# A change to a kernel

A Trainium2 kernel in raw Bass. Each change is traced through the code before it is run; then its result is given, and at the end why.

## The inputs

From the reference program:

~~~python
D_MODEL = 2048
BATCH = 1
SEQ = 256
DEPTH = 1
DEC_BATCH = 8
DEC_SEQ = 4
PAST_LEN = 2048
PAGE_SIZE = 128
N_MIXERS = 4
D_MIX = D_MODEL
D_GROUP = D_MIX // N_MIXERS
N_SUB = 4
D_SUB = D_GROUP // N_SUB
N_PROJ = 8
CONV_A_W = 31
POOL_WINDOWS = (2, 4, 8, 16)
POOL_BUF = max(POOL_WINDOWS) - 1
SCONV_W = 3
CHUNK = 128
D_FF = int(math.ceil(D_MODEL * 8 / 3 / 256) * 256)
EPS = 1e-6
kernel_name = "hybrid_conv_pool_sconv_sgu_decoder_step"
_drawn_inputs = setup_inputs
def setup_inputs(seed: int = 0) -> dict:
    key = jax.random.key(seed)
    ks = jax.random.split(key, 32)
    f32 = jnp.float32
    nrm = lambda k, shape, s: jax.random.normal(k, shape, f32) * s
    return {
        "x_prompt": nrm(ks[0], (BATCH, SEQ, D_MODEL), 1.0),
        "x_sample": nrm(ks[1], (DEC_BATCH, DEC_SEQ, D_MODEL), 1.0),
        "state_conv_a": nrm(ks[2], (DEPTH, DEC_BATCH, CONV_A_W - 1, D_GROUP), 0.5),
        "state_pool": nrm(ks[3], (DEPTH, DEC_BATCH, POOL_BUF, D_GROUP), 1.0),
        "state_sconv": nrm(ks[4], (DEPTH, DEC_BATCH, SCONV_W - 1, D_GROUP), 0.5),
        "norm_mix_g": 1.0 + nrm(ks[5], (DEPTH, D_MODEL), 0.05),
        "w_in": nrm(ks[6], (DEPTH, D_MODEL, N_PROJ * D_GROUP), D_MODEL ** -0.5),
        "conv_a_w": nrm(ks[7], (DEPTH, CONV_A_W, D_GROUP), CONV_A_W ** -0.5),
        "conv_a_b": nrm(ks[8], (DEPTH, D_GROUP), 0.02),
        "ln_a_g": 1.0 + nrm(ks[9], (DEPTH, D_GROUP), 0.05),
        "ln_a_b": nrm(ks[10], (DEPTH, D_GROUP), 0.02),
        "pool_w": nrm(ks[11], (DEPTH, N_SUB, D_SUB, D_SUB), D_SUB ** -0.5),
        "pool_scale": 1.0 + nrm(ks[12], (DEPTH, D_GROUP), 0.1),
        "sconv_w": nrm(ks[13], (DEPTH, SCONV_W, D_GROUP), SCONV_W ** -0.5),
        "sgu_ln_g": 1.0 + nrm(ks[14], (DEPTH, D_GROUP), 0.05),
        "sgu_ln_b": nrm(ks[15], (DEPTH, D_GROUP), 0.02),
        "sgu_w": nrm(ks[16], (DEPTH, N_SUB, CHUNK, CHUNK), CHUNK ** -0.5),
        "sgu_b": 1.0 + nrm(ks[17], (DEPTH, N_SUB, CHUNK), 0.05),
        "out_norm_g": 1.0 + nrm(ks[18], (DEPTH, D_MIX), 0.05),
        "w_out": nrm(ks[19], (DEPTH, D_MIX, D_MODEL), D_MIX ** -0.5),
        "norm_ffn_g": 1.0 + nrm(ks[20], (DEPTH, D_MODEL), 0.05),
        "w_gate": nrm(ks[21], (DEPTH, D_MODEL, D_FF), D_MODEL ** -0.5),
        "w_up": nrm(ks[22], (DEPTH, D_MODEL, D_FF), D_MODEL ** -0.5),
        "w_down": nrm(ks[23], (DEPTH, D_FF, D_MODEL), D_FF ** -0.5),
        "final_norm_g": 1.0 + nrm(ks[24], (D_MODEL,), 0.05),
    }
def setup_inputs(seed=0):
    import zlib
    import numpy as np
    out = dict(_drawn_inputs(seed))
    spreads = {}
    factors = {'conv_a_b': 3.422, 'ln_a_b': 7.105, 'sgu_ln_b': 2.856, 'sgu_b': 4.098}
    for name, (base, spread) in spreads.items():
        noise = np.random.default_rng([zlib.crc32(name.encode()), seed]).standard_normal(out[name].shape)
        drawn = base * np.exp(spread * noise) if base else spread * noise
        out[name] = __import__('jax').numpy.asarray(drawn.astype(out[name].dtype))
    for name, factor in factors.items():
        out[name] = (out[name] * factor).astype(out[name].dtype)
    return out
~~~

## The kernel

This version passes the check below. Parts that the changes do not touch are left out, as marked.

~~~python
from contextlib import ExitStack
import concourse.bass as bass
from concourse import mybir
from concourse.alu_op_type import AluOpType as ALU
ACT = mybir.ActivationFunctionType
F32 = mybir.dt.float32
F32R = mybir.dt.float32r
P = 128
D = 2048
KD = D // P
SEQ = 256
NB, NS = 8, 4
T = SEQ + NB * NS
GRP = 512
NG = GRP // P
F = 5632
NF = F // GRP
CW = 31
PW = 15
SW = 3
EPS = 1e-6
TK = 2
TILE = TK * GRP
RING = 4
BANKS = 6
XQ = 8
AHEAD = RING - 1
GA, GS = CW - 1 + SEQ, CW - 1 + NS
PA, PS = PW + SEQ, PW + NS
CA, CS = SW - 1 + SEQ, SW - 1 + NS
GL, PL, CL = GA + NB * GS, PA + NB * PS, CA + NB * CS
A_VAL, A_GATE, POOL, C_H, C_B, C_C, D_U, D_V = range(8)
STRIPS = [A_GATE, A_VAL, POOL, D_V, D_U, C_H, C_C, C_B]
MIX_A, MIX_B, MIX_C, MIX_D = range(4)
OUT_ORDER = [MIX_B, MIX_D, MIX_A, MIX_C]
PER = D // (TK * P)
T_IN = 0
T_OUT = T_IN + len(STRIPS) * PER
T_G0 = T_OUT + (D // GRP) * PER
T_U0 = T_G0 + PER
T_LOOP = T_U0 + PER
PER_DN = GRP // (TK * P)
BODY = 2 * PER + (D // GRP) * PER_DN
T_END = T_LOOP + (NF - 1) * BODY
TILES = T_END + (D // GRP) * PER_DN
S_OUT = len(STRIPS)
S_G0 = S_OUT + D // GRP
S_U0 = S_G0 + 1
S_LOOP = S_U0 + 1
S_BODY = 2 + D // GRP
S_END = S_LOOP + (NF - 1) * S_BODY
S_ALL = S_END + D // GRP
assert XQ == PER
assert S_BODY * NG % BANKS == 0 and BODY % RING == 0
VECS = [("norm_mix_g", KD), ("conv_a_b", NG), ("ln_a_g", NG), ("ln_a_b", NG), ("pool_scale", NG),
        ("sgu_ln_g", NG), ("sgu_ln_b", NG), ("out_norm_g", KD), ("norm_ffn_g", KD), ("final_norm_g", KD),
        ("sconv_w", SW * NG), ("conv_a_w", CW * NG)]
VROW, NV = {}, 0
for _name, _rows in VECS:
    VROW[_name] = NV
    NV += _rows
NORM = {n: i for i, n in enumerate(["s1", "b_rms", "d_var", "d_rms", "a_var", "a_rms", "c_rms", "s2", "s3"])}
TAKEN = {n: ("var_ready", i + 1) for n, i in NORM.items()}
TAKEN.update({"d_mean": ("d_cent", NG), "a_mean": ("a_cent", NG)})
TAKEN.update({f"b{n}": ("b_out", n + 1) for n in range(NG)})
TAKEN.update({f"vt{n}": ("vt_ready", n + 1) for n in range(3)})
TAKEN.update({f"z{n}": ("d_out", n + 1) for n in range(NG)})
MISC = ["s1", "b0", "b1", "b2", "b3", "b_rms", "d_mean", "d_var", "vt0", "vt1", "vt2", "z0", "z1", "z2", "z3",
        "a_mean", "d_rms", "a_var", "a_rms", "c_rms", "s2", "s3"]
MISC_AT = {name: i for i, name in enumerate(MISC)}
TAPS = {16: 2, 17: 2, 18: 2, 19: 2, 20: 2, 21: 2, 22: 2, 28: 2, 29: 2, 30: 1, 37: 1, 40: 2,
        42: 1, 43: 2, 44: 2, 45: 1, 46: 1, 48: 2}
YP = (2 * NG, NG)
WARM = 10
FOLDED = (1, 2)
PARTS = (slice(0, 160), slice(160, T))
CG = 2
VG = NG - 2
assert sum(TAPS.values()) == CW
DR, AM = 50, 49
VAR_AT = {6: "s1", 35: "b_rms", 38: "d_var", DR + 1: "d_rms", AM + 4: "a_var", AM + 11: "a_rms", 66: "c_rms",
          T_G0 + 4: "s2"}
IN_PAIR = ("b_rms", "a_var", "a_rms")
def full_at(strip, n):
    return (NG - 1) * strip + n + 1
def use_of(strip, n):
    return NG * strip + n
def hybrid_step(nc, a, o):
    ctx = ExitStack()
    with ctx:
        def sb(name, cols, dt=F32):
            return ctx.enter_context(nc.sbuf_tensor(name, [P, cols], dt))
        def sem(name):
            return ctx.enter_context(nc.semaphore(name))
        def blocks(t, n=NG):
            return t.rearrange("p (n t) -> p n t", n=n)
# ... lines 97 to 100 left out
        wh, wl = sb("wh", RING * TILE, F32R), sb("wl", RING * TILE, F32R)
        X = blocks(x_sb[:, :], KD)
        XH, XL = blocks(xh_sb[:, :], KD), blocks(xl_sb[:, :], KD)
        MH, ML = blocks(mh_sb[:, :], KD), blocks(ml_sb[:, :], KD)
        NT = NG * T
        T0, T1, T2, T4 = (blocks(sb(f"work{i}", NT)[:, :]) for i in range(4))
        vt = sb("vt", 3 * GRP)[:, :].rearrange("p (c d) -> p c d", c=3)
        g_sb, p_sb, c_sb = sb("g_sb", NG * GL), sb("p_sb", NG * PL), sb("c_sb", NG * CL)
        G, PP, C = blocks(g_sb[:, :]), blocks(p_sb[:, :]), blocks(c_sb[:, :])
        SG = blocks(g_sb[:, 0:NT])
        HU = blocks(p_sb[:, 0:NT])
        sq_sb = sb("sq_sb", NT)
        SQ = blocks(sq_sb[:, :])
        pair = sb("pair", 3 * T)
        V_SUM = blocks(pair[:, 0:2 * T], 2)
        S_A, S_B = pair[:, 0:PL], pair[:, PL:2 * PL]
        norm0 = sb("norm0", 3 * T)
        SETS = [[t[:, i * T:(i + 1) * T] for i in range(3)] for t in (norm0, pair)]
        s_bc = sb("s_bc", T)
        s2_bc = sb("s2_bc", T)
        sum_sq, one_sq = sb("sum_sq", T), sb("one_sq", T)
        prod, prod_s = one_sq[:, 0:SEQ], sum_sq[:, 0:NG * NB * NS]
        ident, ones, ones_d, ones_g = (sb(n, P) for n in ("ident", "ones", "ones_d", "ones_g"))
# ... lines 124 to 130 left out
        WT, BD = blocks(wt[:, :]), blocks(bd[0:NB * NS, :])
        PWV, BROW = blocks(pw[:, :]), blocks(brow[0:1, :])
        def v(name, b):
            return vec[:, VROW[name] + b:VROW[name] + b + 1]
        def tap(k, b):
            return v("conv_a_w", k * NG + b)
        def halves(buf, b, width, first, at, n):
            prompt = buf[:, b, at:at + first]
            sample = buf[:, b, width:].rearrange("p (s r) -> p s r", s=NB)[:, :, at:at + n]
            return prompt, sample
        def g_at(b, k):
            return halves(G, b, GA, SEQ, k, NS)
        def p_at(b, k):
            return halves(PP, b, PA, SEQ, k, NS)
        def c_at(b, k):
            return halves(C, b, CA, SEQ, k, NS)
        def two(t):
            return t[:, 0:SEQ], t[:, SEQ:T].rearrange("p (s r) -> p s r", s=NB)
        def square_of(b):
            return (T1, T2, T4, SQ)[b // NG][:, b % NG, :]
        def last_square(b):
            return (T0, HU, SG, SQ)[b // NG][:, b % NG, :]
        def gained(b):
            return (T1, T2, T4, T0)[b // NG][:, b % NG, :]
        bank = [ctx.enter_context(nc.psum_tensor(f"bank{i}", [P, 512], F32)) for i in range(BANKS + 2)]
# ... lines 156 to 160 left out
        hi_ready, lo_ready, tile_used = sem("hi_ready"), sem("lo_ready"), sem("tile_used")
        banks_full, banks_free = sem("banks_full"), sem("banks_free")
        misc_full, b_out, vt_ready = sem("misc_full"), sem("b_out"), sem("vt_ready")
        x_hi, x_lo, y_hi, y_lo = sem("x_hi"), sem("x_lo"), sem("y_hi"), sem("y_lo")
        const_ready, pads_ready, bd_zero, masked = (sem(n) for n in ("const_ready", "pads_ready", "bd_zero", "masked"))
        sums, pool_chain, dve_chain, act_chain = (sem(n) for n in ("sums", "pool_chain", "dve_chain", "act_chain"))
        var_ready, sd_ready, r_ready = sem("var_ready"), sem("sd_ready"), sem("r_ready")
        gate_sig, glu_ready, conv_done = sem("gate_sig"), sem("glu_ready"), sem("conv_done")
        pin_ready, cin_ready, pooled = sem("pin_ready"), sem("cin_ready"), sem("pooled")
        d_cent, d_unit, vn_ready, d_out = sem("d_cent"), sem("d_unit"), sem("vn_ready"), sem("d_out")
        a_cent, a_unit, a_act, a_out = sem("a_cent"), sem("a_unit"), sem("a_act"), sem("a_out")
        squares, x_squares = sem("squares"), sem("x_squares")
        d_rms_ready, a_rms_ready, sums_dve, x_folded = (sem(n) for n in (
            "d_rms_ready", "a_rms_ready", "sums_dve", "x_folded"))
        halved, quartered = sem("halved"), sem("quartered")
        block_sum, short_done = sem("block_sum"), sem("short_done")
        scaled = [sem(f"scaled{m}") for m in range(4)]
        mix_hi, mix_lo = [sem(f"mix_hi{m}") for m in range(4)], [sem(f"mix_lo{m}") for m in range(4)]
        conv_s_prod, conv_s_done, conv_p_prod, conv_p_done = (sem(n) for n in (
            "conv_s_prod", "conv_s_done", "conv_p_prod", "conv_p_done"))
        ffn_silu, ffn_scaled = sem("ffn_silu"), sem("ffn_scaled")
        ffn_sig, h_hi, h_lo = sem("ffn_sig"), sem("h_hi"), sem("h_lo")
        a_stored, b_stored, v_stored, c_stored = (sem(n) for n in ("a_stored", "b_stored", "v_stored", "c_stored"))
        last_sq, y_ready, y_stored = sem("last_sq"), sem("y_ready"), sem("y_stored")
        y_gained, s_final, y_pool = sem("y_gained"), sem("s_final"), sem("y_pool")
        SEMS = {"b_out": b_out, "vt_ready": vt_ready, "var_ready": var_ready, "d_cent": d_cent, "a_cent": a_cent, "d_out": d_out}
        def w_rows(w, row, col):
            return w[row:row + TK * P, col:col + GRP].rearrange("(k p) n -> p k n", k=TK)
# ... lines 189 to 202 left out
        def loop_source(g, j):
            if j < PER or j >= BODY - PER:
                w, kt = (a["w_gate"], j) if j < PER else (a["w_up"], j - (BODY - PER))
                return w[kt * TK * P:(kt + 1) * TK * P, bass.ds(g * GRP + GRP, GRP)].rearrange("(k p) n -> p k n", k=TK)
            s, kt = divmod(j - PER, PER_DN)
            return w_down_rows(g, kt)[:, :, s * GRP:(s + 1) * GRP]
        def w_down_rows(g, kt):
            return a["w_down"][bass.ds(g * GRP + kt * TK * P, TK * P), :].rearrange("(k p) n -> p k n", k=TK)
        def slot(buf, t):
            return buf[:, (t % RING) * TILE:(t % RING + 1) * TILE]
        class Chain:
            def __init__(self, eng, s):
                self.eng, self.s, self.n = eng, s, 0
            def __call__(self, ins):
                self.n += 1
                ins.then_inc(self.s, 1)
                self.eng.wait_ge(self.s, self.n)
        def misc_bank(name):
            return bank[BANKS + MISC_AT[name] % 2]
        block = ctx.enter_context(nc.Block())
        @block.sync
        def _(sp):
            def load(t, src, lo_count, landed_in):
                if lo_count is not None:
                    sp.wait_ge(lo_ready, lo_count)
                sp.dma_start(slot(raw, t).rearrange("p (k n) -> p k n", k=TK), src).then_inc(raw_landed[landed_in], 16)
            for t in range(T_LOOP):
                if t < XQ:
                    bs = slice(t * TK, (t + 1) * TK)
                    sp.dma_start(X[:, bs, :], a["x"][:, bs, :]).then_inc(x_landed[t], 16)
                if t == 0:
                    for k, landed in ((0, first_landed), (1, raw_landed[0])):
                        sp.dma_start(raw[:, k * GRP:(k + 1) * GRP], tile_source(0)[:, k, :]).then_inc(landed, 16)
                else:
                    load(t, tile_source(t), t - RING + 1 if t >= RING else None, t % RING)
                if t == XQ:
                    sp.dma_start(WT, a["sgu_wt"]).then_inc(sgu_landed, 16)
                    for buf, width, name in ((G, GA, "hist_a"), (PP, PA, "hist_p"), (C, CA, "hist_c")):
                        sp.dma_start(buf[:, :, width:], a[name]).then_inc(hist_landed, 16)
                    sp.dma_start(PWV, a["pool_w"].rearrange("g c d -> c g d")).then_inc(mats_landed, 16)
                    sp.dma_start(brow[0:1, :], a["sgu_b"].rearrange("(u g) i -> u (g i)", u=1)).then_inc(mats_landed, 16)
            with sp.Fori(0, NF - 1) as g:
                for j in range(BODY):
                    t = T_LOOP + j
                    load(t, loop_source(g, j), g * BODY + (t - RING + 1), t % RING)
            for t in range(T_END, TILES):
                load(t, tile_source(t), t - RING + 1, t % RING)
            for i, h in enumerate(PARTS):
                for m in range(YP[i] // NG, KD // NG):
                    sp.wait_ge(y_ready, i * (KD - YP[0]) // NG + m - YP[i] // NG + 1)
                    bs = slice(m * NG, (m + 1) * NG)
                    sp.dma_start(o["y"][:, bs, h], X[:, bs, h]).then_inc(y_stored, 16)
                for m in range(YP[i] // NG):
                    sp.wait_ge(y_pool, i * YP[0] + m * NG + NG)
                    bs = slice(m * NG, (m + 1) * NG)
                    sp.dma_start(o["y"][:, bs, h], X[:, bs, h]).then_inc(y_stored, 16)
            sp.wait_ge(y_stored, 16 * len(PARTS) * (KD // NG))
            sp.wait_ge(a_stored, 16)
            sp.wait_ge(b_stored, 16)
            sp.wait_ge(v_stored, 16)
            sp.wait_ge(c_stored, 16)
        @block.gpsimd
        def _(pool):
# ... lines 266 to 269 left out
            pool.memset(ones[:, :], 1.0).then_inc(const_ready, 1)
            pool.memset(ones_d[:, :], 1.0 / D).then_inc(const_ready, 1)
            pool.memset(ones_g[:, :], 1.0 / GRP).then_inc(const_ready, 1)
            pool.memset(bd[0:NB * NS, :], 0.0).then_inc(bd_zero, 1)
            pool.memset(G[:, :, 0:CW - 1], 0.0).then_inc(pads_ready, 1)
            pool.memset(PP[:, :, 0:PW], 0.0).then_inc(pads_ready, 1)
            pool.memset(C[:, :, 0:SW - 1], 0.0).then_inc(pads_ready, 1)
            for t in range(PW):
                last = pool.memset(inv[:, t:t + 1], 1.0 / (t + 1))
            last.then_inc(pads_ready, 1)
            def sum_squares(b, last):
                if b == 0:
                    chain(pool.tensor_tensor(sum_sq[:, :], X[:, b, :], X[:, b, :], ALU.mult))
                    return
                chain(pool.tensor_tensor(one_sq[:, :], X[:, b, :], X[:, b, :], ALU.mult))
                ins = pool.tensor_tensor(sum_sq[:, :], sum_sq[:, :], one_sq[:, :], ALU.add)
                if b == last:
                    ins.then_inc(sums, 1)
                else:
                    chain(ins)
            for b in range(1, KD):
                if b == KD - 1 or b // NG in FOLDED and b % NG >= 2:
                    continue
                pool.wait_ge(*((x_folded, FOLDED.index(b // NG) + 1) if b // NG in FOLDED else (x_squares, b + 1)))
                ins = pool.tensor_tensor(sum_sq[:, :], square_of(0) if b == 1 else sum_sq[:, :], square_of(b), ALU.add)
                if b == KD - 2:
                    ins.then_inc(sums, 1)
                else:
                    chain(ins)
            pool.wait_ge(sgu_landed, 16)
            pool.affine_select(out=WT, in_=WT, compare_op=ALU.is_ge, fill=0.0, base=0,
                               pattern=[[0, NG], [1, P]], channel_multiplier=-1).then_inc(masked, 1)
            gs = G[:, :, GA:].rearrange("p b (s r) -> p b s r", s=NB)
            ys = T1[:, :, SEQ:].rearrange("p b (s r) -> p b s r", s=NB)
            ps = prod_s.rearrange("p (b s r) -> p b s r", b=NG, s=NB)
            pool.wait_ge(misc_full, MISC_AT["s1"] + 1)
            pool.wait_ge(vec_landed, 16)
            pool.wait_ge(banks_free, use_of(1, NG - 1) + 1)
            pool.wait_ge(hist_landed, 48)
            for b in range(NG):
                pool.tensor_scalar(ys[:, b], gs[:, b, :, 0:NS], tap(0, b), v("conv_a_b", b), ALU.mult,
                                   ALU.add).then_inc(conv_s_done, 1)
            for i, b in enumerate(range(NG - 1, VG - 1, -1)):
                acc = T1[:, b, 0:SEQ]
                for k in range(CW):
                    src, at = G[:, b, k:k + SEQ], i * CW + k
                    if k == 0:
                        pool.tensor_scalar(acc, src, tap(0, b), v("conv_a_b", b), ALU.mult, ALU.add).then_inc(conv_p_done, 1)
                        continue
                    with_samples = i == 0
                    pool.wait_ge(conv_p_done, at - 1 if k == 1 and i else at)
                    if with_samples:
                        w = vec[:, VROW["conv_a_w"] + k * NG:VROW["conv_a_w"] + (k + 1) * NG]
# ... lines 323 to 326 left out
                    if with_samples:
                        pool.wait_ge(conv_s_prod, k)
                        pool.tensor_tensor(ys, ys, ps, ALU.add).then_inc(conv_s_done, 1)
                    pool.wait_ge(conv_p_prod, at - i)
                    pool.wait_ge(conv_p_done, at)
                    pool.tensor_tensor(acc, acc, prod, ALU.add).then_inc(conv_p_done, 1)
            def block_sums(before, prior):
                pool.wait_ge(squares, before + 2)
                pool.wait_ge(misc_full, MISC_AT[prior] + 1)
                chain(pool.tensor_tensor(one_sq[:, :], SQ[:, 0, :], SQ[:, 1, :], ALU.add))
                for b in range(2, NG):
                    pool.wait_ge(squares, before + b + 1)
                    ins = pool.tensor_tensor(one_sq[:, :], one_sq[:, :], SQ[:, b, :], ALU.add)
                    if b == NG - 1:
                        ins.then_inc(block_sum, 1)
                    else:
                        chain(ins)
            def scale(m, y, r):
                for b in range(NG):
                    g = v("out_norm_g", m * NG + b).to_broadcast([P, T])
                    chain(pool.tensor_tensor(y[:, b, :], y[:, b, :], r, ALU.mult))
                    pool.tensor_tensor(y[:, b, :], y[:, b, :], g, ALU.mult).then_inc(scaled[m], 1)
# ... lines 349 to 353 left out
            for b in range(NG):
                pool.wait_ge(mix_hi[MIX_D], b + 1)
                pool.tensor_tensor(ML[:, MIX_D * NG + b, :], T4[:, b, :], MH[:, MIX_D * NG + b, :].bitcast(F32),
                                   ALU.subtract).then_inc(mix_lo[MIX_D], 1)
            pool.wait_ge(banks_free, use_of(6, NG - 1) + 1)
            for b in range(NG - CG, NG):
                for k in range(SW):
                    for h in range(2):
# ... lines 362 to 369 left out
                        if h == 1:
                            chain(ins)
                pool.tensor_tensor(T2[:, b, :], T2[:, b, :], s_bc[:, :], ALU.mult).then_inc(short_done, 1)
                if b == NG - CG:
                    block_sums(4 * NG, "a_var")
            pool.wait_ge(a_rms_ready, 1)
            scale(MIX_A, T1, SETS[1][1])
            block_sums(5 * NG, "a_rms")
            for b in range(KD):
                pool.wait_ge(banks_free, use_of(S_OUT + b // NG, b % NG) + 1)
                sum_squares(b, KD - 1)
            pool.wait_ge(misc_full, MISC_AT["s2"] + 1)
            for b in range(1, KD - NG):
                pool.wait_ge(last_sq, b + 1)
                ins = pool.tensor_tensor(sum_sq[:, :], last_square(0) if b == 1 else sum_sq[:, :], last_square(b), ALU.add)
                if b == KD - NG - 1:
                    ins.then_inc(sums, 1)
                else:
                    chain(ins)
            pool.wait_ge(y_gained, KD)
            for i, h in enumerate(PARTS):
                pool.wait_ge(s_final, i + 1)
                for b in range(YP[i]):
                    pool.tensor_tensor(X[:, b, h], gained(b)[:, h], s_bc[:, h], ALU.mult).then_inc(y_pool, 1)
        @block.scalar
        def _(act):
            chain = Chain(act, act_chain)
            act.dma_start(vec[:, :], a["vec"]).then_inc(vec_landed, 16)
            def hi(t, landed, used):
                act.wait_ge(raw_landed[t % RING], landed)
                if used is not None:
                    act.wait_ge(tile_used, used)
                act.activation(slot(wh, t), slot(raw, t), ACT.Copy).then_inc(hi_ready, 1)
            def hi_at(t):
                if t < TILES:
                    hi(t, 16 * (t // RING + 1), t - RING + 1 if t >= RING else None)
            def square(src, ready, count, prior=None):
                act.wait_ge(ready, count)
                if prior is not None:
                    act.wait_ge(misc_full, MISC_AT[prior] + 1)
                for b in range(NG):
                    act.activation(SQ[:, b, :], src[:, b, :], ACT.Square).then_inc(squares, 1)
            def root(k):
                act.wait_ge(var_ready, k + 1)
                s = SETS[k in [NORM[name] for name in IN_PAIR]]
                act.activation(s[1], s[0], ACT.Sqrt).then_inc(sd_ready, 1)
            def mixer_hi(m, src):
                for b in range(NG):
                    act.wait_ge(scaled[m], b + 1)
                    act.activation(MH[:, m * NG + b, :], src[:, b, :], ACT.Copy).then_inc(mix_hi[m], 1)
            def table(func):
                act.activation(scrap[:, :], ones[:, 0:1], func)
# ... lines 422 to 424 left out
            def x_part(q):
                act.wait_ge(x_landed[q], 16)
                for b in range(q * TK, (q + 1) * TK):
                    act.activation(XH[:, b, :], X[:, b, :], ACT.Copy, scale=v("norm_mix_g", b)).then_inc(x_hi, 1)
# ... lines 429 to 436 left out
            for t in range(T_LOOP):
# ... lines 438 to 517 left out
                if T_OUT < t <= T_G0 and t % PER == 0:
                    for b in range((t - T_OUT) // PER * NG - NG, (t - T_OUT) // PER * NG):
                        act.wait_ge(banks_free, use_of(S_OUT + b // NG, b % NG) + 1)
                        act.activation(XH[:, b, :], X[:, b, :], ACT.Copy, scale=v("norm_ffn_g", b)).then_inc(y_hi, 1)
                if t == T_U0:
                    for b in range(NG):
                        act.wait_ge(banks_free, use_of(S_G0, b) + 1)
                        act.activation(T0[:, b, :], SG[:, b, :], ACT.Sigmoid).then_inc(ffn_sig, 1)
            def hidden_hi(count):
                for b in range(NG):
                    act.wait_ge(banks_free, count + b + 1)
                    act.activation(MH[:, b, :], HU[:, b, :], ACT.Copy).then_inc(h_hi, 1)
            hidden_hi(use_of(S_U0, 0))
            with act.Fori(0, NF - 1) as g:
                for j in range(BODY):
                    t = T_LOOP + j + AHEAD
                    hi(t, g * (16 * BODY // RING) + 16 * (t // RING + 1), g * BODY + (t - RING + 1))
                    if j == PER:
                        for b in range(NG):
                            act.wait_ge(banks_free, g * (S_BODY * NG) + (use_of(S_LOOP, b) + 1))
                            act.activation(T0[:, b, :], SG[:, b, :], ACT.Sigmoid).then_inc(ffn_sig, 1)
                    if j == BODY - 1:
                        hidden_hi(g * (S_BODY * NG) + use_of(S_LOOP + S_BODY - 1, 0))
            def last_squares(m):
                for b in range(m * NG, m * NG + NG):
                    act.wait_ge(banks_free, use_of(S_END, b) + 1)
                    act.activation(last_square(b), X[:, b, :], ACT.Square).then_inc(last_sq, 1)
            def gain(m):
                for b in range(m * NG, m * NG + NG):
                    act.activation(gained(b), X[:, b, :], ACT.Copy, scale=v("final_norm_g", b)).then_inc(y_gained, 1)
            table(ACT.Sqrt)
            for t in range(T_END, TILES):
                hi_at(t + AHEAD)
                if t > T_END and (t - T_END) % PER_DN == 0:
                    last_squares((t - T_END) // PER_DN - 1)
                    gain((t - T_END) // PER_DN - 1)
            last_squares(KD // NG - 1)
            for i, h in enumerate(PARTS):
                act.wait_ge(var_ready, len(NORM) + i)
                act.activation(SETS[0][1][:, h], SETS[0][0][:, h], ACT.Sqrt).then_inc(sd_ready, 1)
            act.wait_ge(sums, 3)
            gain(KD // NG - 1)
        @block.vector
        def _(dve):
            chain = Chain(dve, dve_chain)
            taps_done = [0]
            def lo(t, count):
                dve.wait_ge(hi_ready, count)
                dve.tensor_tensor(slot(wl, t), slot(raw, t), slot(wh, t).bitcast(F32), ALU.subtract).then_inc(lo_ready, 1)
            def lo_at(t):
                if t < TILES:
                    lo(t, t + 1)
            def strip_block(strip, n, last_tile):
                if n < NG - 1:
                    dve.wait_ge(banks_full, full_at(strip, n))
                else:
                    dve.wait_ge(tile_used, last_tile + 1)
                return bank[use_of(strip, n) % BANKS]
            def in_block(strip, n):
                return strip_block(strip, n, (strip + 1) * PER - 1)
            def x_part(q):
                for b in range(q * TK, (q + 1) * TK):
                    dve.wait_ge(x_hi, b + 1)
                    dve.scalar_tensor_tensor(out=XL[:, b, :], in0=X[:, b, :], scalar=v("norm_mix_g", b),
                                             in1=XH[:, b, :].bitcast(F32), op0=ALU.mult, op1=ALU.subtract).then_inc(x_lo, 1)
            def var_out(name, k_set=0):
                dve.wait_ge(misc_full, MISC_AT[name] + 1)
                dve.tensor_scalar(SETS[k_set][0], misc_bank(name)[:, 0:T], EPS, None, ALU.add).then_inc(var_ready, 1)
            def inv_root(k, dst, k_set=0, cols=slice(0, T), final=None):
                var, r, t = (x[:, cols] for x in SETS[k_set])
                dst = dst[:, cols]
                dve.wait_ge(sd_ready, k + 1)
                chain(dve.reciprocal(r, r))
                chain(dve.tensor_tensor(t, r, r, ALU.mult))
                chain(dve.scalar_tensor_tensor(out=t, in0=t, scalar=-0.5, in1=var, op0=ALU.mult, op1=ALU.mult))
                ins = dve.scalar_tensor_tensor(out=dst, in0=t, scalar=1.5, in1=r, op0=ALU.add, op1=ALU.mult)
                if final is not None:
                    ins.then_inc(final, 1)
                    dve.wait_ge(final, 1 + max(k - NORM["s3"], 0))
                else:
                    chain(ins)
            def fold(dst, src, i):
                dve.tensor_tensor(dst[:, 0:2, :], src[:, 0:2, :], src[:, 2:4, :], ALU.add).then_inc(halved, 1)
                dve.wait_ge(halved, i)
                dve.tensor_tensor(dst[:, 0, :], dst[:, 0, :], dst[:, 1, :], ALU.add).then_inc(quartered, 1)
            def scale_mixer(m, y, k, k_set=0):
                r = SETS[k_set][1]
                inv_root(k, r, k_set)
                for b in range(NG):
                    dve.scalar_tensor_tensor(out=y[:, b, :], in0=y[:, b, :], scalar=v("out_norm_g", m * NG + b),
                                             in1=r, op0=ALU.mult, op1=ALU.mult).then_inc(scaled[m], 1)
            def mixer_lo(m, y):
                for b in range(NG):
                    dve.wait_ge(mix_hi[m], b + 1)
                    dve.tensor_tensor(ML[:, m * NG + b, :], y[:, b, :], MH[:, m * NG + b, :].bitcast(F32),
                                      ALU.subtract).then_inc(mix_lo[m], 1)
# ... lines 614 to 656 left out
            def residual(b, src):
                dve.tensor_tensor(X[:, b, :], src[:, 0:T], X[:, b, :], ALU.add).then_inc(banks_free, 1)
            def hidden(n, src):
                dve.tensor_tensor(HU[:, n, :], src[:, 0:T], SG[:, n, :], ALU.mult).then_inc(banks_free, 1)
            def hidden_lo(b, count):
                dve.wait_ge(h_hi, count)
                dve.tensor_tensor(ML[:, b, :], HU[:, b, :], MH[:, b, :].bitcast(F32), ALU.subtract).then_inc(h_lo, 1)
            def silu(count):
                for n in range(NG):
                    dve.wait_ge(ffn_sig, count + n + 1)
                    dve.tensor_tensor(SG[:, n, :], SG[:, n, :], T0[:, n, :], ALU.mult).then_inc(ffn_silu, 1)
                for n in range(NG):
                    dve.wait_ge(ffn_silu, count + n + 1)
                    dve.tensor_tensor(SG[:, n, :], SG[:, n, :], s_bc[:, :], ALU.mult).then_inc(ffn_scaled, 1)
# ... lines 671 to 680 left out
            for t in range(T_LOOP):
# ... lines 682 to 692 left out
                if t in FOLDED:
                    W = (T1, T2, T4)[t]
# ... lines 695 to 825 left out
            with dve.Fori(0, NF - 1) as g:
                def loop_block(i, n, j):
                    if n < NG - 1:
                        dve.wait_ge(banks_full, g * ((NG - 1) * S_BODY) + full_at(S_LOOP + i, n))
                    else:
                        dve.wait_ge(tile_used, g * BODY + (T_LOOP + j + 1))
                    return bank[use_of(S_LOOP + i, n) % BANKS]
                for j in range(BODY):
# ... lines 834 to 836 left out
                    if j == PER - 1:
                        for n in range(NG):
                            src = loop_block(0, n, j)
                            dve.tensor_tensor(SG[:, n, :], src[:, 0:T], s_bc[:, :], ALU.mult).then_inc(banks_free, 1)
                    if PER < j < BODY - PER and j % PER_DN == PER_DN - 1:
                        s = (j - PER) // PER_DN
# ... lines 843 to 847 left out
                        dve.wait_ge(ffn_scaled, g * NG + 2 * NG)
                        for n in range(NG):
                            hidden(n, loop_block(S_BODY - 1, n, j))
                            if n % TK == TK - 1:
                                for m in range(n - TK + 1, n + 1):
                                    hidden_lo(m, g * NG + (NG + m + 1))
                        lo(t, g * BODY + (t + 1))
            for t in range(T_END, TILES):
                lo_at(t + AHEAD)
                if (t - T_END) % PER_DN == PER_DN - 1:
                    s = (t - T_END) // PER_DN
                    for n in range(NG):
                        residual(s * NG + n, strip_block(S_END + s, n, t))
            dve.wait_ge(last_sq, KD - NG + 2)
            dve.tensor_tensor(one_sq[:, :], SQ[:, 0, :], SQ[:, 1, :], ALU.add).then_inc(sums_dve, 1)
            dve.wait_ge(misc_full, MISC_AT["s3"] + 1)
            for h in PARTS:
                dve.tensor_scalar(SETS[0][0][:, h], misc_bank("s3")[:, h], EPS, None, ALU.add).then_inc(var_ready, 1)
            for i, h in enumerate(PARTS):
                inv_root(NORM["s3"] + i, s_bc[:, :], cols=h, final=s_final)
                s_all = s_bc[:, h].unsqueeze(1).to_broadcast([P, NG, h.stop - h.start])
                for m in range(YP[i] // NG, KD // NG):
                    bs = slice(m * NG, (m + 1) * NG)
                    dve.wait_ge(y_gained, (m + 1) * NG)
                    dve.tensor_tensor(X[:, bs, h], (T1, T2, T4, T0)[m][:, :, h], s_all, ALU.mult).then_inc(y_ready, 1)
        @block.tensor
        def _(pe):
            def into(name):
                i = MISC_AT[name]
                if i >= 2:
                    s, count = TAKEN[MISC[i - 2]]
                    pe.wait_ge(SEMS[s], count)
                return misc_bank(name)
            def mean_of(name, ready, src):
                M = into(name)
                pe.wait_ge(*ready)
                pe.matmul(M[:, 0:T], ones_g[:, :], src, start=True, stop=True).then_inc(misc_full, 1)
            def turn(name, parts):
                for out, in_ in parts:
                    k = in_.shape[0]
                    last = pe.transpose(out, in_, ident[0:k, 0:k])
                last.then_inc(misc_full, 1)
            def products(t, banks, moving, first, last, free_count, moving_ready=None):
                W_H, W_L = (slot(x, t).rearrange("p (k n) -> p k n", k=TK) for x in (wh, wl))
                if moving_ready is not None:
                    pe.wait_ge(*moving_ready)
                for n in range(NG):
                    if first and not (isinstance(free_count, int) and free_count + n <= 0):
                        pe.wait_ge(banks_free, free_count + n)
                    for k in range(TK):
                        hi_, lo_ = moving(k)
                        cols = slice(n * P, (n + 1) * P)
                        pe.matmul(banks[n][:, 0:T], W_H[:, k, cols], hi_, start=(first and k == 0), stop=False)
                        pe.matmul(banks[n][:, 0:T], W_H[:, k, cols], lo_, start=False, stop=False)
                        mm = pe.matmul(banks[n][:, 0:T], W_L[:, k, cols], hi_, start=False, stop=(last and k == TK - 1))
                    if last and n < NG - 1:
                        mm.then_inc(banks_full, 1)
                mm.then_inc(tile_used, 1)
            def strip_banks(strip):
                return [bank[use_of(strip, n) % BANKS] for n in range(NG)]
            def tile(t, strip, kt, tiles, xh, xl, base, moving_ready=None):
                pe.wait_ge(lo_ready, t + 1)
                products(t, strip_banks(strip), lambda k: (xh[:, base + k, :], xl[:, base + k, :]), kt == 0,
                         kt == tiles - 1, use_of(strip, 0) - BANKS + 1, moving_ready)
# ... lines 912 to 914 left out
            for k in range(TK):
                pe.wait_ge(*((first_lo, 1) if k == 0 else (lo_ready, 1)))
                pe.wait_ge(x_lo, k + 1)
                for n in range(NG):
# ... lines 919 to 922 left out
                    mm = pe.matmul(out, w_l, XH[:, k, :], start=False, stop=False)
            mm.then_inc(tile_used, 1)
            for t in range(1, T_LOOP):
                if t < T_OUT:
# ... lines 927 to 930 left out
                    m, half = OUT_ORDER[kt // 2], kt % 2
                    tile(t, S_OUT + s, kt, PER, MH, ML, m * NG + half * TK,
                         (mix_lo[m], half * TK + TK) if s == 0 else None)
                else:
                    s, kt = divmod(t - T_G0, PER)
                    tile(t, S_G0 + s, kt, PER, XH, XL, kt * TK, (y_lo, kt * TK + TK) if s == 0 else None)
                if t == 5:
                    M = into("s1")
                    pe.wait_ge(const_ready, 4)
                    pe.wait_ge(sums, 1)
                    pe.matmul(M[:, 0:T], ones_d[:, :], sum_sq[:, :], start=True, stop=False)
                    pe.wait_ge(x_squares, KD)
                    pe.matmul(M[:, 0:T], ones_d[:, :], square_of(KD - 1), start=False, stop=True).then_inc(misc_full, 1)
                if 28 <= t <= 29:
                    for b in (0, 1) if t == 28 else (2, 3):
                        M = into(f"b{b}")
                        pe.wait_ge(pooled, b + 1)
                        if b == 0:
                            pe.wait_ge(mats_landed, 32)
                        pe.matmul(M[:, 0:T], PWV[:, b, :], T2[:, b, :], start=True, stop=True).then_inc(misc_full, 1)
                if t == 33:
                    mean_of("b_rms", (quartered, 1), SQ[:, 0, :])
                    mean_of("d_mean", (quartered, 2), V_SUM[:, 0, :])
                if t == 37:
                    mean_of("d_var", (quartered, 3), SQ[:, 0, :])
# ... lines 956 to 960 left out
                if t in (44, 46):
# ... lines 962 to 964 left out
                    for b in (0, 1) if t == 44 else (2, 3):
# ... lines 966 to 972 left out
                        bias = BROW[:, b, 0:NS].unsqueeze(1).to_broadcast([1, NB, NS])
                        pe.matmul(out, ones[0:1, :], bias, start=False, stop=True).then_inc(misc_full, 1)
                if t == AM:
                    M = into("a_mean")
# ... lines 977 to 979 left out
                    for b in range(NG):
                        last = pe.matmul(M[:, 0:T], ones_g[:, :], T1[:, b, :], start=(b == 0), stop=(b == NG - 1))
                    last.then_inc(misc_full, 1)
                if t == DR:
                    mean_of("d_rms", (block_sum, 1), one_sq[:, :])
# ... lines 985 to 990 left out
                if t == T_G0 + 3:
                    M = into("s2")
                    pe.wait_ge(sums, 2)
                    pe.matmul(M[:, 0:T], ones_d[:, :], sum_sq[:, :], start=True, stop=True).then_inc(misc_full, 1)
            with pe.Fori(0, NF - 1) as g:
                for j in range(BODY):
                    t = T_LOOP + j
                    down = PER <= j < BODY - PER
                    if down:
                        i, kt = (j - PER) // PER_DN + 1, (j - PER) % PER_DN
                        tiles, xh, xl, base = PER_DN, MH, ML, kt * TK
                    else:
                        i, kt = (0, j) if j < PER else (S_BODY - 1, j - (BODY - PER))
                        tiles, xh, xl, base = PER, XH, XL, kt * TK
                    pe.wait_ge(lo_ready, g * BODY + (t + 1))
                    products(t, strip_banks(S_LOOP + i), lambda k: (xh[:, base + k, :], xl[:, base + k, :]), kt == 0,
                             kt == tiles - 1, g * (NG * S_BODY) + (use_of(S_LOOP + i, 0) - BANKS + 1),
                             (h_lo, g * NG + NG) if j == PER else None)
            for t in range(T_END, TILES):
                s, kt = divmod(t - T_END, PER_DN)
                tile(t, S_END + s, kt, PER_DN, MH, ML, kt * TK, (h_lo, (NF - 1) * NG + kt * TK + TK) if s == 0 else None)
            M = into("s3")
            pe.wait_ge(sums, 3)
            pe.matmul(M[:, 0:T], ones_d[:, :], sum_sq[:, :], start=True, stop=False)
            pe.wait_ge(last_sq, KD - 1)
            pe.matmul(M[:, 0:T], ones_d[:, :], SQ[:, NG - 2, :], start=False, stop=False)
            pe.wait_ge(sums_dve, 1)
            pe.matmul(M[:, 0:T], ones_d[:, :], one_sq[:, :], start=False, stop=False)
            pe.wait_ge(last_sq, KD)
            pe.matmul(M[:, 0:T], ones_d[:, :], SQ[:, NG - 1, :], start=False, stop=True).then_inc(misc_full, 1)
def kernel(**inputs):
    import numpy as np
    import concourse.bacc as bacc
    from concourse.bass_utils import run_bass_kernel_spmd
    def rows(name):
        return np.asarray(inputs[name]).reshape(-1, P).T
    def history(name, width, new):
        h = np.asarray(inputs[name])[0].reshape(NB, width, NG, P).transpose(3, 2, 0, 1)
        return np.pad(h, ((0, 0), (0, 0), (0, 0), (0, new))).reshape(P, NG, NB * (width + new))
    tokens = np.concatenate([np.asarray(inputs["x_prompt"])[0], np.asarray(inputs["x_sample"]).reshape(NB * NS, D)])
    host = {
        "x": tokens.reshape(T, KD, P).transpose(2, 1, 0),
        "vec": np.concatenate([rows(name) for name, _ in VECS], axis=1),
        "hist_a": history("state_conv_a", CW - 1, NS),
        "hist_p": history("state_pool", PW, NS),
        "hist_c": history("state_sconv", SW - 1, NS),
        "sgu_wt": np.asarray(inputs["sgu_w"])[0].transpose(2, 0, 1),
    }
    for name in ("w_in", "w_out", "w_gate", "w_up", "w_down", "pool_w", "sgu_b"):
        host[name] = np.asarray(inputs[name])[0]
    shapes = {"y": (P, KD, T), "a": (P, NG, GL - SEQ), "p": (P, NG, PL - SEQ), "c": (P, NG, CL - SEQ),
              "v": (P, NG, NB * NS)}
    nc = bacc.Bacc("TRN2", target_bir_lowering=False, num_devices=1)
    arrays, ins = {}, {}
    for name, x in host.items():
        x = np.ascontiguousarray(x)
        arrays[f"in_{name}"] = x
        ins[name] = nc.dram_tensor(f"in_{name}", x.shape, mybir.dt.from_np(x.dtype), kind="ExternalInput").ap()
    outs = {n: nc.dram_tensor(f"out_{n}", s, F32, kind="ExternalOutput").ap() for n, s in shapes.items()}
    hybrid_step(nc, ins, outs)
    got = run_bass_kernel_spmd(nc, [arrays], core_ids=[0]).results[0]
    y = got["out_y"].transpose(2, 1, 0).reshape(T, D)
    def state(x, kept):
        def last(r):
            r = r[..., -kept:]
            return np.ascontiguousarray(r.transpose(2, 3, 1, 0).reshape(1, -1, kept, GRP))
        return last(x[:, :, None, :kept]), last(x[:, :, kept:].reshape(P, NG, NB, -1))
    new_a, new_p, new_c = (state(got[f"out_{n}"], k) for n, k in (("a", CW - 1), ("p", PW), ("c", SW - 1)))
    chunk_v = got["out_v"].transpose(2, 1, 0).reshape(1, NB, NS, GRP)
    return (np.ascontiguousarray(y[:SEQ]).reshape(1, SEQ, D), np.ascontiguousarray(y[SEQ:]).reshape(NB, NS, D),
            *new_a, *new_p, *new_c, np.ascontiguousarray(chunk_v))
~~~

## The check

Each version is built for the chip and then run in the instruction-level simulator with its race detector on. The run must end, and the outputs must be finite and agree with the reference within bounds. A version can fail by a data race, a semaphore race, a deadlock, NaN or inf, wrong values, a read of memory that it has not written, or a refusal by the build. The simulator fills memory that was never written with NaN and refuses most reads of bytes that still belong to an earlier tile.

## Change 1, to the kernel above

~~~diff
--- before.py
+++ after.py
@@ -68,10 +68,10 @@
 MISC = ["s1", "b0", "b1", "b2", "b3", "b_rms", "d_mean", "d_var", "vt0", "vt1", "vt2", "z0", "z1", "z2", "z3",
         "a_mean", "d_rms", "a_var", "a_rms", "c_rms", "s2", "s3"]
 MISC_AT = {name: i for i, name in enumerate(MISC)}
-TAPS = {16: 2, 17: 2, 18: 2, 19: 2, 20: 2, 21: 2, 22: 2, 28: 2, 29: 2, 30: 1, 37: 1, 40: 2,
-        42: 1, 43: 2, 44: 2, 45: 1, 46: 1, 48: 2}
+TAPS = {16: 2, 17: 2, 18: 2, 19: 2, 20: 2, 21: 2, 22: 2, 28: 2, 29: 2, 30: 2, 33: 1, 37: 1, 40: 2,
+        42: 1, 43: 2, 44: 2, 45: 1, 46: 1}
 YP = (2 * NG, NG)
-WARM = 10
+WARM = 9
 FOLDED = (1, 2)
 PARTS = (slice(0, 160), slice(160, T))
 CG = 2
@@ -173,6 +173,7 @@
         d_rms_ready, a_rms_ready, sums_dve, x_folded = (sem(n) for n in (
             "d_rms_ready", "a_rms_ready", "sums_dve", "x_folded"))
         halved, quartered = sem("halved"), sem("quartered")
+        last_full, last_free = sem("last_full"), sem("last_free")
         block_sum, short_done = sem("block_sum"), sem("short_done")
         scaled = [sem(f"scaled{m}") for m in range(4)]
         mix_hi, mix_lo = [sem(f"mix_hi{m}") for m in range(4)], [sem(f"mix_lo{m}") for m in range(4)]
@@ -288,11 +289,11 @@
                 else:
                     chain(ins)
             for b in range(1, KD):
-                if b == KD - 1 or b // NG in FOLDED and b % NG >= 2:
+                if b >= KD - 2 or b // NG in FOLDED and b % NG >= 2:
                     continue
                 pool.wait_ge(*((x_folded, FOLDED.index(b // NG) + 1) if b // NG in FOLDED else (x_squares, b + 1)))
                 ins = pool.tensor_tensor(sum_sq[:, :], square_of(0) if b == 1 else sum_sq[:, :], square_of(b), ALU.add)
-                if b == KD - 2:
+                if b == KD - 3:
                     ins.then_inc(sums, 1)
                 else:
                     chain(ins)
@@ -386,7 +387,7 @@
                     ins.then_inc(sums, 1)
                 else:
                     chain(ins)
-            pool.wait_ge(y_gained, KD)
+            pool.wait_ge(y_gained, KD - NG)
             for i, h in enumerate(PARTS):
                 pool.wait_ge(s_final, i + 1)
                 for b in range(YP[i]):
@@ -551,12 +552,18 @@
                 if t > T_END and (t - T_END) % PER_DN == 0:
                     last_squares((t - T_END) // PER_DN - 1)
                     gain((t - T_END) // PER_DN - 1)
-            last_squares(KD // NG - 1)
+            for i, h in enumerate(PARTS):
+                for n in range(NG):
+                    act.wait_ge(last_free, i * NG + n + 1)
+                    act.activation(SQ[:, n, h], X[:, KD - NG + n, h], ACT.Square).then_inc(last_sq, 1)
             for i, h in enumerate(PARTS):
                 act.wait_ge(var_ready, len(NORM) + i)
-                act.activation(SETS[0][1][:, h], SETS[0][0][:, h], ACT.Sqrt).then_inc(sd_ready, 1)
-            act.wait_ge(sums, 3)
-            gain(KD // NG - 1)
+                act.activation(SETS[i][1][:, h], SETS[i][0][:, h], ACT.Sqrt).then_inc(sd_ready, 1)
+                if i == 0:
+                    act.wait_ge(sums, 3)
+                for n in range(NG):
+                    act.activation(T0[:, n, h], X[:, KD - NG + n, h], ACT.Copy,
+                                   scale=v("final_norm_g", KD - NG + n)).then_inc(y_gained, 1)
         @block.vector
         def _(dve):
             chain = Chain(dve, dve_chain)
@@ -857,19 +864,39 @@
                 if (t - T_END) % PER_DN == PER_DN - 1:
                     s = (t - T_END) // PER_DN
                     for n in range(NG):
-                        residual(s * NG + n, strip_block(S_END + s, n, t))
-            dve.wait_ge(last_sq, KD - NG + 2)
-            dve.tensor_tensor(one_sq[:, :], SQ[:, 0, :], SQ[:, 1, :], ALU.add).then_inc(sums_dve, 1)
-            dve.wait_ge(misc_full, MISC_AT["s3"] + 1)
-            for h in PARTS:
-                dve.tensor_scalar(SETS[0][0][:, h], misc_bank("s3")[:, h], EPS, None, ALU.add).then_inc(var_ready, 1)
-            for i, h in enumerate(PARTS):
-                inv_root(NORM["s3"] + i, s_bc[:, :], cols=h, final=s_final)
+                        if s < KD // NG - 1:
+                            residual(s * NG + n, strip_block(S_END + s, n, t))
+            def last_residual(i):
+                for n in range(NG):
+                    dve.wait_ge(last_full, i * NG + n + 1)
+                    x = X[:, KD - NG + n, PARTS[i]]
+                    dve.tensor_tensor(x, bank[use_of(S_ALL - 1, n) % BANKS][:, PARTS[i]], x, ALU.add).then_inc(last_free, 1)
+            def last_variance(i):
+                dve.wait_ge(misc_full, MISC_AT["s3"] + i + 1)
+                dve.tensor_scalar(SETS[i][0][:, PARTS[i]], misc_bank("s3")[:, PARTS[i]], EPS, None,
+                                  ALU.add).then_inc(var_ready, 1)
+            def last_scale(i, m):
+                h, bs = PARTS[i], slice(m * NG, (m + 1) * NG)
                 s_all = s_bc[:, h].unsqueeze(1).to_broadcast([P, NG, h.stop - h.start])
-                for m in range(YP[i] // NG, KD // NG):
-                    bs = slice(m * NG, (m + 1) * NG)
+                if m < KD // NG - 1:
                     dve.wait_ge(y_gained, (m + 1) * NG)
-                    dve.tensor_tensor(X[:, bs, h], (T1, T2, T4, T0)[m][:, :, h], s_all, ALU.mult).then_inc(y_ready, 1)
+                else:
+                    dve.wait_ge(y_gained, KD - NG + (i + 1) * NG)
+                dve.tensor_tensor(X[:, bs, h], (T1, T2, T4, T0)[m][:, :, h], s_all, ALU.mult).then_inc(y_ready, 1)
+            last_residual(0)
+            dve.wait_ge(last_sq, KD)
+            h = PARTS[0]
+            chain(dve.tensor_tensor(SQ[:, 0:2, h], SQ[:, 0:2, h], SQ[:, 2:4, h], ALU.add))
+            dve.tensor_tensor(SQ[:, 0, h], SQ[:, 0, h], SQ[:, 1, h], ALU.add).then_inc(sums_dve, 1)
+            last_residual(1)
+            last_variance(0)
+            inv_root(NORM["s3"], s_bc[:, :], 0, PARTS[0], s_final)
+            last_scale(0, 2)
+            last_variance(1)
+            last_scale(0, 3)
+            inv_root(NORM["s3"] + 1, s_bc[:, :], 1, PARTS[1], s_final)
+            for m in range(YP[1] // NG, KD // NG):
+                last_scale(1, m)
         @block.tensor
         def _(pe):
             def into(name):
@@ -940,6 +967,7 @@
                     pe.wait_ge(sums, 1)
                     pe.matmul(M[:, 0:T], ones_d[:, :], sum_sq[:, :], start=True, stop=False)
                     pe.wait_ge(x_squares, KD)
+                    pe.matmul(M[:, 0:T], ones_d[:, :], square_of(KD - 2), start=False, stop=False)
                     pe.matmul(M[:, 0:T], ones_d[:, :], square_of(KD - 1), start=False, stop=True).then_inc(misc_full, 1)
                 if 28 <= t <= 29:
                     for b in (0, 1) if t == 28 else (2, 3):
@@ -1006,18 +1034,40 @@
                     products(t, strip_banks(S_LOOP + i), lambda k: (xh[:, base + k, :], xl[:, base + k, :]), kt == 0,
                              kt == tiles - 1, g * (NG * S_BODY) + (use_of(S_LOOP + i, 0) - BANKS + 1),
                              (h_lo, g * NG + NG) if j == PER else None)
-            for t in range(T_END, TILES):
+            for t in range(T_END, TILES - PER_DN):
                 s, kt = divmod(t - T_END, PER_DN)
                 tile(t, S_END + s, kt, PER_DN, MH, ML, kt * TK, (h_lo, (NF - 1) * NG + kt * TK + TK) if s == 0 else None)
             M = into("s3")
-            pe.wait_ge(sums, 3)
-            pe.matmul(M[:, 0:T], ones_d[:, :], sum_sq[:, :], start=True, stop=False)
-            pe.wait_ge(last_sq, KD - 1)
-            pe.matmul(M[:, 0:T], ones_d[:, :], SQ[:, NG - 2, :], start=False, stop=False)
-            pe.wait_ge(sums_dve, 1)
-            pe.matmul(M[:, 0:T], ones_d[:, :], one_sq[:, :], start=False, stop=False)
-            pe.wait_ge(last_sq, KD)
-            pe.matmul(M[:, 0:T], ones_d[:, :], SQ[:, NG - 1, :], start=False, stop=True).then_inc(misc_full, 1)
+            for i, h in enumerate(PARTS):
+                for kt in range(PER_DN):
+                    t = TILES - PER_DN + kt
+                    if i == 0:
+                        pe.wait_ge(lo_ready, t + 1)
+                    for n in range(NG):
+                        if i == 0 and kt == 0:
+                            pe.wait_ge(banks_free, use_of(S_ALL - 1, n) - BANKS + 1)
+                        out = bank[use_of(S_ALL - 1, n) % BANKS][:, h]
+                        for k in range(TK):
+                            at = k * GRP + n * P
+                            w_h, w_l = (slot(x, t)[:, at:at + P] for x in (wh, wl))
+                            x_h, x_l = (x[:, kt * TK + k, h] for x in (MH, ML))
+                            pe.matmul(out, w_h, x_h, start=(kt == 0 and k == 0), stop=False)
+                            pe.matmul(out, w_h, x_l, start=False, stop=False)
+                            mm = pe.matmul(out, w_l, x_h, start=False, stop=(kt == PER_DN - 1 and k == TK - 1))
+                        if kt == PER_DN - 1:
+                            mm.then_inc(last_full, 1)
+                        if i == 1 and kt == PER_DN - 1 and n == 1:
+                            pe.wait_ge(sums, 3)
+                            pe.matmul(M[:, PARTS[0]], ones_d[:, :], sum_sq[:, PARTS[0]], start=True, stop=False)
+                            pe.wait_ge(sums_dve, 1)
+                            pe.matmul(M[:, PARTS[0]], ones_d[:, :], SQ[:, 0, PARTS[0]], start=False,
+                                      stop=True).then_inc(misc_full, 1)
+            h = PARTS[1]
+            pe.matmul(M[:, h], ones_d[:, :], sum_sq[:, h], start=True, stop=False)
+            for n in range(NG):
+                pe.wait_ge(last_sq, KD + n + 1)
+                last = pe.matmul(M[:, h], ones_d[:, :], SQ[:, n, h], start=False, stop=(n == NG - 1))
+            last.then_inc(misc_full, 1)
 def kernel(**inputs):
     import numpy as np
     import concourse.bacc as bacc
~~~

### Trace

1. Hunks in order.
- `TAPS` moves two taps earlier (30: 2, 33: 1, 48 gone); `WARM` 10 to 9.
- New semaphores `last_full`, `last_free`.
- GpSimd's first sum stops at b = 13; `sums` is incremented there.
- GpSimd's final wait becomes `y_gained` >= 12.
- ScalarE squares and gains the last four blocks per part (`SQ`, `T0`, `SETS[i]`).
- VectorE does the last residual per part, folds `SQ` part 0, and runs variance and scale per part.
- PE adds `square_of(14)` to the s1 group.
- PE runs the last strip per part and two s3 groups in `M = misc_bank("s3")`.

2. Constants. PER = 8, PER_DN = 2, S_OUT = 8, S_G0 = 12, S_LOOP = 14, S_BODY = 6, S_END = 74, S_ALL = 78. The last strip is 77, `use_of` = 308..311, banks 308 % 6 = 2, then 3, 4, 5. `MISC_AT["s3"]` = 21, so M is `bank[7]`. PARTS are columns 0:160 and 160:288. A bank tile is [128, 512] fp32, one 2 KiB bank.

3. `TAPS` sum: 7×2 = 14, plus 28, 29, 30 = 6 gives 20, plus 33, 37 = 22, 40 = 24, 42 = 25, 43, 44 = 29, 45, 46 = 31 = CW. The assert holds. The users of `TAPS` and `WARM` (conv_taps, the warm-up) are left out.

4. First sum. GpSimd skips b >= 14 and b in {6, 7, 10, 11}; b = 13 is not folded (13 // 4 = 3) and increments `sums`. PE waits `x_squares` >= 16 before reading `square_of(14)` = `SQ[:, 2]` and `square_of(15)`. Sixteen blocks are still summed.

5. GpSimd tail. It reads `gained(b)` for b < YP[i] <= 8, that is T1, T2; `y_gained` >= 12 covers those gains. For part 1 it writes X blocks 0..3, VectorE `last_scale(1, m)` blocks 4..15. The split matches the sync queue: `y_ready` counts 1, 2 for part 0 (m = 2, 3) and 2 + m - 1 + 1 = 3, 4, 5 for part 1, and VectorE increments in the order (0,2), (0,3), (1,1), (1,2), (1,3).

6. Counts on the new path. `last_full`: 4 per part, waited as i×4 + n + 1. `last_free`: the same. `last_sq`: 12 from the loop, 16 after part 0, 20 after part 1; VectorE waits 16, PE waits 17..20. `misc_full`: 22 after s3 part 0, 23 after part 1; `last_variance` waits 22, 23. `var_ready`: 9, 10 against `len(NORM) + i`. `sd_ready` 9, 10 against `k + 1`. `y_gained`: 16 after part 0, 20 after part 1, against `KD - NG + (i + 1) * NG`. `banks_free` waits 303..306, and strips up to 76 give 308. The dropped `tile_used` increments for the last two tiles: `hi_at` waits at most TILES - 1 - 4 + 1 = TILES - 4, and `strip_block(76, 3)` waits TILES - 2, the count after the last `tile()` call. Every count is reachable.

7. Can the waits form a cycle? PE, in part 1, kt = 1, after n = 1, waits `sums_dve` >= 1. That needs the fold, which needs `last_sq` 16, `last_free` 4, `last_full` 4, all from part 0. VectorE then runs `last_residual(1)`, waiting `last_full` 5..8; PE issues n = 2, 3 after the s3 part-0 matmuls without waiting on VectorE again. PE's last waits need `last_free` 5..8 through ScalarE, which squares both parts before its first `var_ready` wait. No cycle.

8. Do PE and VectorE meet in one strip bank? VectorE:
`dve.wait_ge(last_full, i * NG + n + 1)` then reads `bank[...][:, PARTS[i]]`.
PE for i = 1: `out = bank[use_of(S_ALL - 1, n) % BANKS][:, h]`, and the only waits in the loop above that line are guarded by `if i == 0`. Run it: i = 0, kt = 1, n = 0 increments `last_full` to 1, and VectorE may read bank 2, columns 0:160, all 128 partitions. PE finishes n = 1..3 and goes straight to i = 1, kt = 0, n = 0, six matmuls into bank 2, columns 160:288, with `start=True` on the first. Nothing makes PE wait on `last_free`; that semaphore is waited on by ScalarE only. The same holds for banks 3, 4, 5. For n = 3, `last_full` reaches 4 and PE writes bank 5 three blocks later. The first line that orders PE after the part-0 reads is `pe.wait_ge(sums_dve, 1)`, after kt = 0 of all four banks and kt = 1 of n = 0, 1 have been issued. The Trainium skill, "PSUM — Partial Sum Buffer", states that two engines on the same bank and 32-partition quadrant at once raise a collision error even at disjoint columns, and that the guard must be by bank, not address. The VectorE read of part 0 and the PE write of part 1 are unordered accesses to one bank: a PSUM bank conflict.

9. Values in those banks. The same page says a `first_mm` matmul clears bits over the bank, not data. Part 0's group has stopped before part 1 starts, so its columns keep the finished sums. The fault in step 8 is ordering, not arithmetic.

10. Bank 7. PE writes `M[:, PARTS[0]]` (`misc_full` 22), later `M[:, h]` for part 1 with `start=True`, with no wait before the first matmul and `last_sq` waits after. `last_variance(0)` reads `misc_bank("s3")[:, 0:160]` after `last_residual(1)`. PE's part-1 matmuls over `SQ[:, n, h]` wait `last_sq` 17..20, which come from those same residuals via ScalarE, not from `var_ready`. So the VectorE read of bank 7 and these four PE writes are unordered as well: a second bank conflict, later than the first.

11. SBUF, briefly. `SETS[1]` lives in `pair`; `last_variance(1)` writes `SETS[1][0]` part 1 before ScalarE's root reads it (`var_ready` 10), and `inv_root` writes r and t before reading. `T0` part 0 is overwritten after `act.wait_ge(sums, 3)`, which follows GpSimd's reads of `last_square(0..3)`. The fold's two adds are chained, and PE reads `SQ[:, 0, part 0]` after `sums_dve`. `last_scale(0, 3)` writes X blocks 12..15 part 0 after `y_gained` 16, behind ScalarE's reads. Operands are SBUF or one PSUM input on VectorE; GpSimd touches no PSUM. The moved taps rest on unseen lines.

12. Weighing. Counts, cycles and first writes close. Two unordered PSUM bank pairs remain: part-1 matmuls into banks 2..5 against `last_residual(0)` (step 8), met first and unordered on every schedule, and bank 7 (step 10). The forecast is a data race reported as a PSUM bank conflict in the last strip; a pass would need a detector that tracks bytes rather than banks.

Verdict before the run: it fails with a data race (chance of passing: 14 in 100).

### Result

The version failed with a data race.

~~~text
PsumBankConflict: PSUM bank conflict (core 0): DVE READ(bank2) and the earlier PE WRITE(bank2) both use PSUM bank 2, partitions 0-31, and nothing orders them: the earlier instruction is PE instruction #8705 and engine DVE is only synchronized with PE instructions through #8686.
Prior Instruction I-7151 :  PE Matmult out=[dt.float32@bank2_set+160:[[512, 128], [1, 128]]] in=[dt.float32r@mh_sb_set+160:[[4608, 128], [1, 128]], dt.float32r@wh_set+2048:[[4096, 128], [1, 128]]] start_tensor_calc=True stop_tensor_calc=False tile_size=(128, 128) tile_position=(0, 0) 
Current Instruction I-3158 : DVE TensorTensor wait:S[last_full]>=1 out=[dt.float32@x_sb_set+3456:[[4608, 128], [1, 160]]] in=[dt.float32@bank2_set:[[512, 128], [1, 160]], dt.float32@x_sb_set+3456:[[4608, 128], [1, 160]]] op=AluOpType.add  update:S[last_free]++1
~~~

## Trying a fix

Step 8 found it: PE I-7151 writes bank 2 from column 160 while DVE I-3158 (`last_full` >= 1) reads columns 0:160. Part 1 must wait per bank on `last_free`. Step 10's bank 7 pair needs `var_ready` 9, which marks the part-0 variance read.

~~~diff
--- before.py
+++ after.py
@@ -1047,4 +1047,6 @@
                         if i == 0 and kt == 0:
                             pe.wait_ge(banks_free, use_of(S_ALL - 1, n) - BANKS + 1)
+                        if i == 1 and kt == 0:
+                            pe.wait_ge(last_free, n + 1)
                         out = bank[use_of(S_ALL - 1, n) % BANKS][:, h]
                         for k in range(TK):
@@ -1064,4 +1066,5 @@
                                       stop=True).then_inc(misc_full, 1)
             h = PARTS[1]
+            pe.wait_ge(var_ready, len(NORM))
             pe.matmul(M[:, h], ones_d[:, :], sum_sq[:, h], start=True, stop=False)
             for n in range(NG):
~~~

`last_free` 1..4 come from `last_residual(0)`, which needs only part 0's `last_full` 1..4. `var_ready` 9 comes from `last_variance(0)`, which needs `last_full` 8 and `misc_full` 22, both issued before the new wait. Neither wait closes a cycle, and both bank pairs become ordered. The remaining risk is a hidden race in the per-part `SQ`, `T0` or `X` accesses; their waits and disjoint columns appear sound, so a pass is likely. Chance of passing: 88 in 100.

The patched version passed the check.

The run confirms the two bank-order waits together; neither was tried alone, and the patched version was not run on a chip. It cures the race: PE's writes now follow VectorE's part-0 reads. It keeps the per-part tail, but gives up PE running past those reads, in banks 2..5 and in bank 7. The second wait could instead be spared by giving the part-1 sums bank 6, last used by `s2`, with `last_variance(1)` reading that bank; this was not tried.

## Why change 1 failed

The rule comes from the Trainium skill, "PSUM — Partial Sum Buffer": two engines on one bank and quadrant at once collide even at disjoint columns. Before the change a strip's bank was rewritten only after the `banks_free` wait in `products`, and the s3 bank took one group, read after it ended. On a chip the harm comes where the accesses overlap: that page reports status 1004 and wrong read data.

The trace in hindsight. The forecast was right, and step 8 decided it. Step 11 has a slip that decided nothing: it says that `inv_root` writes `r` before reading it, but its first line, `chain(dve.reciprocal(r, r))`, reads `r`. That is safe, because ScalarE's Sqrt wrote it before the `sd_ready` wait passes. The result settles the closing doubt: for this PE and VectorE pair in PSUM the detector goes by banks, not bytes. The bank 7 conflict of step 10 was not reached by the failing run; the patched version orders that pair with its `var_ready` wait. Step 3 left the users of `TAPS` and `WARM` to left-out lines; the patch does not touch them, and the patched version passed with the change's values.

To carry over. When a matmul output is split into column parts so that another engine reads one part while PE computes the next, check that each part has its own PSUM bank or that a wait, direct or through another engine, orders PE's next write to the bank after the read; disjoint columns give no protection.
